# A change to a kernel

A Trainium2 kernel in raw Bass. Each change is traced through the code before it is run; then its result is given, and at the end why.

## The inputs

From the reference program:

~~~python
D_MODEL = 1024
BATCH = 1
SEQ = 256
DEPTH = 1
HEAD_DIM = 64
SWA_Q_HEADS = 8
SWA_KV_HEADS = 2
SWA_GROUP = SWA_Q_HEADS // SWA_KV_HEADS
WINDOW = 128
FOX_HEADS = 4
MLA_HEADS = 4
MLA_Q_RANK = 256
MLA_KV_RANK = 128
MLA_NOPE_DIM = 64
MLA_ROPE_DIM = 32
MLA_V_DIM = 64
ROPE_THETA = 10000.0
REL_BUCKETS = 32
REL_MAX_DIST = 128
D_FF = 2816
CONV_WIDTH = 3
Q_BLOCK = 128
EPS = 1e-6
NEG_INF = -1e30
SWA_WIDTH = SWA_Q_HEADS * HEAD_DIM
FOX_WIDTH = FOX_HEADS * HEAD_DIM
MLA_WIDTH = MLA_HEADS * MLA_V_DIM
MIX_WIDTH = SWA_WIDTH + FOX_WIDTH + MLA_WIDTH
SWA_COLS = (SWA_Q_HEADS + 2 * SWA_KV_HEADS) * HEAD_DIM
FOX_COLS = 3 * FOX_HEADS * HEAD_DIM + FOX_HEADS
MLA_COLS = MLA_Q_RANK + MLA_KV_RANK + MLA_ROPE_DIM
IN_COLS = SWA_COLS + FOX_COLS + MLA_COLS
MLA_QK_DIM = MLA_NOPE_DIM + MLA_ROPE_DIM
DEPTH_2 = 2
N_SB_HEADS = 8
N_MOBA_HEADS = 8
N_ATT_HEADS = N_SB_HEADS + N_MOBA_HEADS
ATT_W = N_ATT_HEADS * HEAD_DIM
SB_QBLOCK = 128
MOBA_BLOCK = 256
MOBA_TOPK = 3
NEG = -1e30
def setup_inputs(seed=0):
    out = dict(first_inputs(seed))
    for name, value in second_inputs(seed + 1).items():
        if name != "x":
            out[name + "_2"] = value
    return out
def setup_inputs(seed=0):
    import zlib
    import numpy as np
    out = dict(_drawn_inputs(seed))
    spreads = {}
    factors = {'swa_sinks': 3.27, 'conv_b': 2.961, 'ret_gn_2': 4.108}
    for name, (base, spread) in spreads.items():
        noise = np.random.default_rng([zlib.crc32(name.encode()), seed]).standard_normal(out[name].shape)
        drawn = base * np.exp(spread * noise) if base else spread * noise
        out[name] = __import__('jax').numpy.asarray(drawn.astype(out[name].dtype))
    for name, factor in factors.items():
        out[name] = (out[name] * factor).astype(out[name].dtype)
    return out
~~~

## The kernel

This version passes the check below. Parts that the changes do not touch are left out, as marked.

~~~python
import math
from contextlib import ExitStack
import concourse.bass as bass
import numpy as np
from concourse import mybir
F32 = mybir.dt.float32
F32R = mybir.dt.float32r
ACT = mybir.ActivationFunctionType
ALU = mybir.AluOpType
P = 128
S = 256
D = 1024
DT = D // P
FF = 2816
FT = FF // P
# ... lines 16 to 23 left out
RET_H, RET_DV = 4, 512
# ... lines 25 to 34 left out
LAT0, LAT1, KA, QA0, ROWS0, ROWS1, MLA, QA1, QF, KF = range(10)
# ... lines 36 to 43 left out
class Phase:
    def __init__(self, name, n, kt, nb, per_unit, chunk0, unit0):
        self.name, self.n, self.kt, self.nb, self.per_unit = name, n, kt, nb, per_unit
        self.chunk0, self.unit0 = chunk0, unit0
# ... lines 48 to 56 left out
    def halves(self, c):
# ... lines 58 to 60 left out
        elif self.name == "w_in" and c in (ROWS0, ROWS1):
# ... lines 62 to 70 left out
        ph = out[name] = Phase(name, n, kt, nb, per, chunk, unit)
        chunk, unit = chunk + n, unit + ph.units
    return out
PH = lay_out_phases()
ORDER = list(PH.values())
CHUNKS = sum(ph.n for ph in ORDER)
def phase_of(chunk):
    for ph in ORDER:
# ... lines 79 to 87 stand in the diff
    for at, steps_, f in ADA_STEPS:
        if at == name:
            return n + sum(f(i) for i in range(c))
        n += sum(f(i) for i in range(steps_))
# ... lines 92 to 94 left out
for _name, _n in [("pre", 8), ("qlat", 2), ("kvlat", 1), ("group", 8), ("post", 8), ("ffnpre", 8), ("conv_w", 132),
                  ("conv_b", 44), ("ffnpost", 8), ("norms2", 32), ("ada_b", 96), ("gn", 16), ("final", 8),
                  ("sinks", 8), ("fbias", 1), ("fsel", 4), ("rel", 8)]:
    COLS[_name] = (sum(v[1] for v in COLS.values()), _n)
NCOLS = sum(v[1] for v in COLS.values())
TAB1 = [("mask", 384), ("cos", S), ("sin", S), ("perm", P)]
TAB2 = [("mask", 384), ("cos", S), ("sin", S), ("perm", P), ("tri", P), ("negones", P), ("strict", 384)]
TAB3 = [("cos", S), ("sin", S), ("decay", RET_H * 384)]
ARENA = 17152
ADA0 = ARENA - 2 * CHUNK
EARLY = [("y", 2048), ("sq", 2048)]
# ... lines 106 to 108 left out
FFN = EARLY + [("u", 1024), ("g", 512), ("hid", 512)]
ATT2 = [("q", 2048), ("k", 2048), ("v", 2048)] + TAB2 + [("z", 384 * 8), ("s", 1152)]
RET = [("q", 2048), ("k", 2048), ("v", 4096)] + TAB3 + [("inner", 1536), ("t", 2048), ("sq", 1024), ("g", 2048), ("rb", S)]
# ... lines 112 to 114 left out
class Step:
    def __init__(self, j, i=None):
        self.j, self.i = j, i
    def n(self, f):
        if self.i is None:
            return f(self.j)
        by = f(self.j + UNROLL) - f(self.j)
        return self.i * by + f(self.j) if by else f(self.j)
def steps(eng, n, lead, tail, body):
    lead = min(lead, n)
    trips = (n - lead - tail) // UNROLL
    if trips < 2:
        trips = 0
    for c in range(lead):
        body(Step(c))
    if trips:
        with eng.Fori(0, trips) as i:
            for j in range(UNROLL):
                body(Step(lead + j, i))
    for c in range(lead + trips * UNROLL, n):
        body(Step(c))
NORM_GROUPS = [[8], [2, 1], [4, 2], [2], [8], [8], [8], [8], [8], [8], [8], [8]]
PRE, LATENT, GROUP, GROUP_F, POST, FFNPRE, FFNPOST, L0, L0F, L1, L1F, FINAL = range(12)
AHEAD = {FFNPRE: "up", L0: "qkv", L0F: "gu0", L1: "ret_in", L1F: "gu1"}
# ... lines 139 to 144 left out
    return sum(norm_tiles(i) for i in range(norm))
def tiles_before(norm):
    return sum(norm_tiles(i) for i in SPLITS if i < norm)
def x_before(norm):
    return sum(norm_tiles(i) for i in RESIDUALS if i < norm)
def groups_before(norm):
    return sum(len(NORM_GROUPS[i]) for i in range(norm))
def gathered_before(norm):
    return sum(additions(i, n) for i in range(norm) for n in NORM_GROUPS[i])
# ... lines 154 to 165 left out
    at = 0
# ... lines 167 to 174 left out
def build(nc, dram):
    ctx = ExitStack()
    with ctx:
# ... lines 178 to 185 left out
        hid_hi, hid_lo = sb("hid_hi", FT * S, F32R), sb("hid_lo", FT * S, F32R)
# ... lines 187 to 207 left out
        e0, a1, ff, a2, rt = parts(EARLY), parts(ATT1), parts(FFN), parts(ATT2), parts(RET, ARENA)
# ... lines 209 to 231 left out
        lin_free = [sem(f"lin_free{i}") for i in range(2)]
# ... lines 233 to 251 left out
        conv_in, conv_tap, gelu_ready, hid_ready, hid_hh, hid_tiles = (sem(n) for n in (
            "conv_in", "conv_tap", "gelu_ready", "hid_ready", "hid_hh", "hid_tiles"))
        ret_rot, ret_s, ret_inner, v_centred, ret_o, ret_sq, ret_added, ret_ssum, ret_ms, ret_root, ret_diag, ret_rbc = (
            sem(n) for n in ("ret_rot", "ret_s", "ret_inner", "v_centred", "ret_o", "ret_sq", "ret_added", "ret_ssum", "ret_ms",
                             "ret_root", "ret_diag", "ret_rbc"))
        ret_t, ret_y, ret_hh, ret_tiles = (sem(n) for n in ("ret_t", "ret_y", "ret_hh", "ret_tiles"))
        def units_done(eng, unit):
            for b in range(2):
                n = (unit + 1 - b) // 2
                if n > 0:
                    eng.wait_ge(lin_free[b], n)
        def unit_free(eng, ph, step, f):
            if ph.unit0 + f(step.j) >= 2:
                eng.wait_ge(lin_free[(ph.unit0 + f(step.j)) % 2], step.n(lambda c: (ph.unit0 + f(c)) // 2))
        def leave(ins, unit):
            return ins.then_inc(lin_free[unit % 2], 1)
# ... lines 268 to 275 left out
        NORM = {
# ... lines 277 to 290 left out
        RET_IN_AT = FT - DT
# ... lines 292 to 380 left out
        def _(sp):
            for k in (0, DT // 2):
                cut = slice(k * S, (k + DT // 2) * S)
                sp.dma_start(x[:, cut], dram["x"][:, cut]).then_inc(x_in[2 * k // DT], 16)
# ... lines 385 to 387 left out
            def load_ada(step, f):
# ... lines 389 to 391 left out
                sp.dma_start(ada_raw[slot], dram["ada"][bass.ds(step.n(lambda c: f(c) * P), P), :]).then_inc(ada_in[slot], 16)
# ... lines 393 to 401 left out
            def phase(ph):
                load = weights_of(ph)
                def one(step):
                    load(step)
                    if ph.name == "w_in" and step.j == 1:
                        sp.dma_start(cond_silu, dram["cond"]).then_inc(cond_in, 16)
                    if ph.name == "w_in" and step.j == 2:
                        sp.dma_start(arena[:, TAB1_AT:TAB1_AT + dram["tab1"].shape[1]], dram["tab1"]).then_inc(tab1_in, 16)
                    for m in range(ada_here(ph.name, step.j)):
                        load_ada(step, lambda c, m=m: ada_before(ph.name, c) + m)
# ... lines 412 to 417 left out
                    steps(sp, ph.n, *((6, 1) if ph.name == "gu0" else (4, 0)), one)
# ... lines 419 to 426 left out
            for k in (0, DT // 2):
                sp.wait_ge(x_tiles, x_before(FINAL) + k + DT // 2)
                cut = slice(k * S, (k + DT // 2) * S)
                sp.dma_start(dram["out"][:, cut], e0["y"][:, cut]).then_inc(y_out, 16)
            sp.wait_ge(y_out, 32)
        @block.gpsimd
        def _(pool):
            added = [0]
            def add_squares(i):
                sq, k0 = NORM[i][1], 0
                for n in NORM_GROUPS[i]:
                    acc = sq[:, k0 * S:(k0 + 1) * S]
                    for k in range(k0 + 1, k0 + 1 + additions(i, n)):
                        pool.wait_ge(sq_ready, scaled_before(i) + k + 1)
                        if k > k0 + 1:
# ... lines 442 to 444 left out
                    k0 += n
            def hidden(step):
                j = step.j
                at, cut = S * (j % 2), bass.ds(step.n(lambda c: c * S), S)
                hid = ff["hid"][:, at:at + S]
                pool.wait_ge(gelu_ready, step.n(lambda c: c + 1))
                nc.gpsimd.tensor_tensor(hid, ff["u"][:, 2 * at + S:2 * at + 2 * S], ff["g"][:, at:at + S], ALU.mult)\
# ... lines 452 to 464 stand in the diff
                    for b in range(2):
                        nc.gpsimd.tensor_tensor(settled_tile(c, b), settled_tile(c, b), rbc_copy, ALU.mult)\
                            .then_inc(settled, 1)
            for i in range(len(NORM_GROUPS)):
# ... lines 469 to 475 stand in the diff
                        nc.gpsimd.tensor_tensor(rt["sq"][:, 0:512], rt["sq"][:, 0:512], rt["sq"][:, 512:1024], ALU.add)\
                            .then_inc(ret_added, 1)
                if i == FFNPRE:
                    steps(pool, PH["up"].n, 2, 1, hidden)
        @block.scalar
        def _(act):
# ... lines 482 to 486 left out
            def hi(chunk, step=None, ph=None, ahead=None):
                if chunk >= CHUNKS or chunk in SPLIT_AHEAD.values() and ahead is None:
                    return
                of, c = phase_of(chunk)
                at = (lambda f: f(chunk)) if step is None else (lambda f: step.n(lambda c: f(ph.chunk0 + c + 1)))
                act.wait_ge(raw_in[chunk % RAW_SLOTS], at(lambda k: 16 * (k // RAW_SLOTS + 1)))
                for half, (a, b) in enumerate(of.halves(c)):
                    if ahead in (0, 1) and half != ahead:
                        continue
                    if chunk >= SPLIT_SLOTS:
                        before, cb = phase_of(chunk - SPLIT_SLOTS)
                        used = 1 if b <= before.halves(cb)[0][1] else 2
                        act.wait_ge(half_done, at(lambda k: 2 * (k - SPLIT_SLOTS) + used))
                    nc.scalar.activation(w_hi[chunk % SPLIT_SLOTS][:, a:b], raw[chunk % RAW_SLOTS][:, a:b], ACT.Copy)\
                        .then_inc(hi_ready, 1)
# ... lines 502 to 510 left out
            def round_tile(i, k):
                _, _, tmp, _, shift, dst, _ = NORM[i]
                cut = slice(k * S, (k + 1) * S)
                act.wait_ge(t_ready, scaled_before(i) + k + 1)
                if shift(k) is None:
                    ins = nc.scalar.activation(dst[:, cut], tmp[:, cut], ACT.Copy)
                else:
                    ins = nc.scalar.activation(dst[:, cut], tmp[:, cut], ACT.Identity, bias=shift(k))
                ins.then_inc(hh_ready, 1)
# ... lines 520 to 540 left out
            def exp_head(n, base, a, sink):
                hs = head_stats(n)
                s = three_of(a["s"], n)
                act.wait_ge(scores_read, base + n + 1)
# ... lines 545 to 581 left out
            act.wait_ge(lin_free[0], 1)
            act.wait_ge(lin_free[1], 1)
# ... lines 584 to 628 left out
            nc.scalar.activation(a, a, ACT.Exp, scale=-1.0).then_inc(f_in, 1)
# ... lines 630 to 663 left out
            def copy_units(ph, norm):
                per = ph.per_unit
                def leave_unit(step):
# ... lines 667 to 669 left out
                    cut = bass.ds(step.n(lambda c: ((c + 1) // per - 1) * w), w)
                    bank = lin[(ph.unit0 + u) % 2][:, 0:w]
                    nc.scalar.activation(NORM[norm][1][:, cut], bank, ACT.Square).then_inc(sq_ready, w // S)
# ... lines 673 to 704 left out
            def conv_start(step):
# ... lines 706 to 709 left out
                for s in range(2):
                    ins = nc.scalar.activation(
                        ff["u"][:, 512 * (j % 2) + S * s:512 * (j % 2) + S * s + S],
                        lin[(ph.unit0 + j) % 2][:, S * s:S * s + S], ACT.Identity,
                        scale=at_col(step.n(lambda c: cw + 88 + 2 * (c - 1) + s)),
                        bias=at_col(step.n(lambda c: cb + 2 * (c - 1) + s)))
                ins.then_inc(conv_in, 1)
            def gelu(step):
                j = step.j - 2
                act.wait_ge(lin_free[(ph.unit0 + j) % 2], step.n(lambda c: (ph.unit0 + c - 2) // 2 + 1))
# ... lines 720 to 722 left out
            def round_hid(step, lag, unit0=None):
                j = step.j - lag
                if unit0 is None:
                    act.wait_ge(hid_ready, step.n(lambda c: c - lag + 1))
                else:
                    act.wait_ge(lin_free[(unit0 + j) % 2], step.n(lambda c: (unit0 + c - lag) // 2 + 1))
                nc.scalar.activation(hid_hi[:, bass.ds(step.n(lambda c: (c - lag) * S), S)],
                                     ff["hid"][:, S * (j % 2):S * (j % 2) + S], ACT.Copy).then_inc(hid_hh, 1)
# ... lines 731 to 768 left out
            def qkv_unit(c):
                finished(ph, c)
                bank = lin[(ph.unit0 + c) % 2]
                if c == 0:
                    act.wait_ge(h_tiles, tiles_before(L0F))
# ... lines 774 to 801 left out
            def square_unit(ph, norm, unit, step=Step(0)):
                at = (lambda f: f(unit)) if step.i is None else (lambda f: step.n(lambda c: f(c // 2 - 2)))
                act.wait_ge(lin_free[(ph.unit0 + unit) % 2], at(lambda u: (ph.unit0 + u) // 2 + 1))
                w = DT // ph.units * S
                cut = bass.ds(at(lambda u: u * w), w)
                if norm in DEFERRED:
                    for b in range(w // S):
                        k = at(lambda u: u * (w // S) + b)
                        nc.scalar.activation(z_cut(norm, k, 0), x[:, bass.ds(k * S, S)], ACT.Identity, scale=gains(norm, k))\
                            .then_inc(z_hh, 1)
                nc.scalar.activation(NORM[norm][1][:, cut], x[:, cut], ACT.Square).then_inc(sq_ready, w // S)
            def round_shift(i, part=0):
                act.wait_ge(gain_ready, (L0, L0F, L1, L1F).index(i) + 1)
                nc.scalar.activation(z_shift(i, 0, part), shifts(i, part), ACT.Copy).then_inc(z_shift_hi, 1)
            def leave_first(ph, c):
                act.wait_ge(half_done, 2 * (ph.chunk0 + c + 1))
                for b in range(2):
                    nc.scalar.activation(settled_chunk(c)[:, b * ZW:(b + 1) * ZW], start_banks[c][b][:, 0:ZW], ACT.Copy)\
                        .then_inc(first_left, 1)
            def start_deferred(i):
                ph = PH[AHEAD[i]]
# ... lines 823 to 833 stand in the diff
            base = HEADS1
            for n in range(HEADS2):
                exp_head(n, base, a2, None)
# ... lines 837 to 839 left out
                if n:
                    act.wait_ge(trans, base + n)
# ... lines 842 to 847 left out
            act.wait_ge(trans, base + n)
# ... lines 849 to 861 left out
            square_unit(ph, L0F, 3)
            hi(SPLIT_AHEAD[L0F], ahead=1)
            start_deferred(L0F)
            def swiglu(ph):
                def silu(step):
                    j = step.j - 1
                    act.wait_ge(half_done, step.n(lambda c: 2 * (ph.chunk0 + c)))
                    nc.scalar.activation(ff["g"][:, S * (j % 2):S * (j % 2) + S], lin[(ph.unit0 + j) % 2][:, 0:S], ACT.Silu)\
                        .then_inc(gelu_ready, 1)
                def step_(step):
                    if step.i is None and step.j < 3:
                        return
                    hi(ph.chunk0 + step.j + 1, step if step.i is not None else None, ph)
                    silu(step)
                    round_hid(step, 1, ph.unit0)
                def silu_settled(c):
                    act.wait_ge(settled, 4 * deferred_before(L0F if ph.name == "gu0" else L1F) + 2 * c + 1)
# ... lines 879 to 885 stand in the diff
                steps(act, ph.n, 4, 1, step_)
                silu(Step(ph.n))
                round_hid(Step(ph.n), 1, ph.unit0)
            def down(ph, norm):
                def one(step):
                    hi(ph.chunk0 + step.j + 1, step if step.i is not None else None, ph)
                    if step.i is None and step.j == 0 and norm in DEFERRED:
                        round_shift(norm)
                    if step.j >= 4 and step.j % 2 == 0:
                        square_unit(ph, norm, step.j // 2 - 2, step)
                steps(act, ph.n, 4, 1, one)
                square_unit(ph, norm, DT - 2)
                if norm in SPLIT_AHEAD:
                    hi(SPLIT_AHEAD[norm], ahead=0)
                warm_root(norm)
                square_unit(ph, norm, DT - 1)
            swiglu(PH["gu0"])
# ... lines 903 to 926 left out
            def ret_round(h):
                for m in range(2):
                    act.wait_ge(ret_y, 2 * h + m + 1)
# ... lines 930 to 936 stand in the diff
                    ret_unit(c - 1)
                if at_squares(c) is not None:
                    ret_squares(at_squares(c))
# ... lines 940 to 947 left out
            for c in range(ph.n):
                hi(ph.chunk0 + c + 1)
                if c == 0:
                    round_shift(L1F)
# ... lines 952 to 966 left out
        def _(pe):
# ... lines 968 to 977 left out
            def by_feature(ph, step, first_tiles=None, rhs=None, k0=lambda c: 0, midway=None, free=True):
                j = step.j
                f = lambda c: (c + ph.per_unit) // ph.per_unit - 1
                whi, wlo = weights(ph.chunk0 + j, step, ph)
                if j % ph.per_unit == 0 and free:
                    unit_free(pe, ph, step, f)
                bank = lin[(ph.unit0 + f(j)) % 2]
                r_hi, r_lo = rhs or (h_hi, h_lo)
                blocks = ph.nb * ph.kt
                cut2 = ph.halves(j)[1][0] // P
                order = [(b, k) for b in range(ph.nb) for k in range(ph.kt)]
                if first_tiles is not None:
                    order.sort(key=lambda o: o[1])
                half_at = 0
                for n, (b, k) in enumerate(order):
                    if midway and n == blocks // 2:
                        midway()
                    at = b * ph.kt + k
                    if at >= cut2 and half_at == 0:
                        half_at = 1
                        second_half(ph, step)
                    if first_tiles is not None and b == 0:
                        pe.wait_ge(first_tiles[0], first_tiles[1] + k + 1)
                    cut = slice(at * P, at * P + P)
                    t = slice((k0(j) + k) * S, (k0(j) + k + 1) * S)
                    first = n == 0 if first_tiles is not None else k == 0
                    ins = three(bank[:, b * S:(b + 1) * S], (whi[:, cut], wlo[:, cut]), r_hi[:, t], r_lo[:, t],
                                start=first and j % ph.per_unit == 0,
                                stop=(k == ph.kt - 1 and j % ph.per_unit == ph.per_unit - 1))
                    if at in (cut2 - 1, blocks - 1):
                        ins.then_inc(half_done, 1)
# ... lines 1009 to 1035 left out
            def sums(i, wait=0, bank=tra[1]):
                sq, k0, added = NORM[i][1], 0, gathered_before(i)
# ... lines 1038 to 1076 left out
            def score_head(n, base, head):
                out = sco[n % 2]
                if n >= 2:
                    pe.wait_ge(scores_read, base + n - 1)
# ... lines 1081 to 1088 left out
            def turn_head(n, base, a):
                s = three_of(a["s"], n)
                pe.wait_ge(probs, base + n + 1)
                if n >= 2:
                    pe.wait_ge(trans_out, base + n - 1)
# ... lines 1094 to 1107 left out
            def softmax_heads(heads, base, a, pair0, scored=0):
                for n in range(scored, 2):
                    score_head(n, base, heads[n])
                for n in range(len(heads) + 1):
# ... lines 1112 to 1115 left out
                    if n:
                        pe.wait_ge(trans_out, base + n)
                        values(n - 1, two(a["pT"], n - 1), heads[n - 1]["v"], pair0 + (n - 1) // 2)
            def bank_free(unit):
                if unit >= 2:
                    pe.wait_ge(lin_free[unit % 2], unit // 2)
                return lin[unit % 2]
            def features(ph, c, bank, nb, kt, rhs=(h_hi, h_lo), first_tiles=None, hooks={}, whole=True):
# ... lines 1124 to 1128 left out
                for n, (b, k) in enumerate(order):
# ... lines 1130 to 1137 left out
                    cut, t = slice(at * P, at * P + P), slice(k * S, (k + 1) * S)
# ... lines 1139 to 1163 left out
            def score_pair(p):
# ... lines 1165 to 1168 left out
                last = len(ways[0]) - 1
# ... lines 1170 to 1227 left out
            up, wide = 2 * 384, 384
# ... lines 1229 to 1248 left out
            latent(1, 1, up, (2,), P).then_inc(mla_units, 1)
# ... lines 1250 to 1316 left out
            for b in range(DT):
                if b == DT // 2:
                    second_half(ph, Step(4))
                for k in range(2):
                    cut = slice((2 * b + k) * P, (2 * b + k + 1) * P)
# ... lines 1322 to 1330 left out
            def start_chunk(ph, c, i, hooks={}):
# ... lines 1332 to 1336 left out
                for n, (b, k) in enumerate(order):
# ... lines 1338 to 1345 left out
                    cut = slice(at * P, at * P + P)
# ... lines 1347 to 1350 left out
            def deferred_phase(name, i, sums_at, rhs=None, k0=lambda c: 0):
# ... lines 1352 to 1356 left out
                for c in (2, 3):
                    pe.wait_ge(lin_free[(ph.unit0 + c) % 2], (ph.unit0 + c) // 2 - 1)
# ... lines 1359 to 1367 left out
            def down_phase(name, base):
                ph = PH[name]
                def one(step):
                    if step.i is None and step.j < 2:
                        pe.wait_ge(hid_tiles, base + HALF * (step.j + 1))
                    by_feature(ph, step, rhs=(hid_hi, hid_lo), k0=lambda c: HALF * (c % 2))
# ... lines 1374 to 1425 left out
            for c in range(ph.n):
                by_feature(ph, Step(c), (o_tiles, 0) if c == 0 else None)
            pe.wait_ge(scores_read, HEADS1 + HEADS2)
            swiglu_phase("gu0", L0F, 10)
            down_phase("dn0", FT)
            ret_rhs, ret_at = (hid_hi, hid_lo), RET_IN_AT
            deferred_phase("ret_in", L1, 8, ret_rhs, lambda c: ret_at)
            ph = PH["ret_in"]
# ... lines 1434 to 1440 stand in the diff
                    for d in range(2):
                        t = (2 * h + d) * S
                        ins = nc.tensor.matmul(out[:, a:b], rt["k"][:, t + kt * P:t + kt * P + P], rt["q"][:, t + kt * P:t + S],
# ... lines 1444 to 1458 left out
            def ret_sums(h):
                pe.wait_ge(ret_inner, RET_H)
# ... lines 1461 to 1466 left out
            def ret_spread(h):
                if h:
                    pe.wait_ge(ret_t, h)
                for r in range(2):
                    pe.wait_ge(ret_diag, 2 * h + r + 1)
                    ins = nc.tensor.matmul(ret_rbc_of(h)[:, r * P:(r + 1) * P], ones[:, 0:P], diag[:, r * P:(r + 1) * P],
                                           start=True, stop=True)
                ins.then_inc(ret_rbc, 1)
            for c in range(4, ph.n):
                sums_of = (lambda h=at_sums(c): ret_sums(h)) if at_sums(c) is not None else None
                if ph.row(c):
                    by_wide_row(ph, c, sums_of, ret_rhs, ret_at)
                else:
                    by_feature(ph, Step(c), midway=sums_of, rhs=ret_rhs, k0=lambda c: ret_at)
                if c in AT_SCORES:
                    ret_scores(AT_SCORES[c])
                if at_spread(c) is not None:
                    ret_spread(at_spread(c))
                if at_values(c) is not None:
                    ret_values(at_values(c))
            ph = PH["ret_o"]
            for c in range(ph.n):
                by_feature(ph, Step(c), (ret_tiles, 0) if c == 0 else None, rhs=(hid_hi, hid_lo))
            swiglu_phase("gu1", L1F, 8)
            down_phase("dn1", 2 * FT)
            norm(FINAL)
        @block.vector
        def _(dve):
# ... lines 1495 to 1499 left out
            tt, stt, ts = nc.vector.tensor_tensor, nc.vector.scalar_tensor_tensor, nc.vector.tensor_scalar
            def lo(chunk, step=None, ph=None, ahead=None):
                if chunk >= CHUNKS or chunk in SPLIT_AHEAD.values() and ahead is None:
                    return
                of, c = phase_of(chunk)
                at = (lambda f: f(chunk)) if step is None else (lambda f: step.n(lambda c: f(ph.chunk0 + c + 1)))
                s = chunk % SPLIT_SLOTS
                for half, (a, b) in enumerate(of.halves(c)):
                    if ahead in (0, 1) and half != ahead:
                        continue
                    dve.wait_ge(hi_ready, at(lambda k: 2 * k + half + 1))
                    tt(w_lo[s][:, a:b], raw[chunk % RAW_SLOTS][:, a:b], w_hi[s][:, a:b].bitcast(F32), ALU.subtract)\
                        .then_inc(split_ready, 1)
# ... lines 1513 to 1531 left out
            def scale_tile(i, k):
                src, _, tmp, gain_ = NORM[i][:4]
                cut = slice(k * S, (k + 1) * S)
# ... lines 1535 to 1543 left out
            def tiles_of(i):
                _, _, tmp, _, shift, hi_, lo_ = NORM[i]
                def rest_of(k):
                    cut = slice(k * S, (k + 1) * S)
                    dve.wait_ge(hh_ready, tiles_before(i) + k + 1)
                    if shift(k) is None:
                        ins = tt(lo_[:, cut], tmp[:, cut], hi_[:, cut].bitcast(F32), ALU.subtract)
                    else:
                        ins = stt(lo_[:, cut], tmp[:, cut], shift(k), hi_[:, cut].bitcast(F32), ALU.add, ALU.subtract)
                    ins.then_inc(h_tiles, 1)
# ... lines 1554 to 1559 left out
            def norm_residual(i):
                rstd(i)
                dve.wait_ge(rbc_ready, i + 1)
                for q in range(DT // 2 + 1):
                    if q < DT // 2:
                        y = v3(e0["y"][:, 2 * q * S:2 * (q + 1) * S], 2)
                        tt(y, y, over(rbc, 2), ALU.mult).then_inc(t_ready, 2)
                    if q:
                        cut = slice(2 * (q - 1) * S, 2 * q * S)
                        dve.wait_ge(t_ready, scaled_before(i) + 2 * q)
                        tt(x[:, cut], x[:, cut], e0["y"][:, cut], ALU.add).then_inc(x_tiles, 2)
# ... lines 1571 to 1581 left out
            def pieces(name, step):
                for m in range(ada_here(name, step.j)):
                    piece(step, lambda c, m=m: ada_before(name, c) + m)
# ... lines 1585 to 1595 left out
            tt(sq[:, 0:S], sq[:, 0:S], sq[:, S:2 * S], ALU.add).then_inc(pre_added, 1)
            norm_h(PRE, lambda: lo(0))
            def rotary(n, tile, cos, sin, nt):
# ... lines 1599 to 1603 left out
                tt(tile, tile, tmp, ALU.add).then_inc(rot_done, 1)
            ROT_BANK = [tra[0], side] + att + att
            ROT_TMP = [a1["f_q"], a1["f_k"]] + [a2["rot"]] * 4
            def score_head(n, base, head, a):
                hs = head_stats(n)
                s, out = three_of(a["s"], n), sco[n % 2]
                dve.wait_ge(scores, base + n + 1)
                if n >= 3:
                    dve.wait_ge(trans, base + n - 2)
# ... lines 1613 to 1617 left out
            def weigh_head(n, base, head, a):
                hs = head_stats(n)
                s = three_of(a["s"], n)
                dve.wait_ge(exps, base + n + 1)
# ... lines 1622 to 1734 left out
            ph = PH["up"]
            cw = COLS["conv_w"][0]
            def taps(step):
# ... lines 1738 to 1740 left out
                for back in (1, 2):
                    for s in range(2):
                        u = ff["u"][:, 512 * (j % 2) + S * s:512 * (j % 2) + S * s + S]
                        w = cols[:, bass.ds(step.n(lambda c: cw + 44 * (2 - back) + 2 * (c - 1) + s), 1)]
# ... lines 1745 to 1747 left out
                        if back == 1:
                            ins.then_inc(conv_tap, 1)
                ins.then_inc(lin_free[(ph.unit0 + j) % 2], 1)
# ... lines 1751 to 1763 stand in the diff
                    lo(ph.chunk0 + c + 1, step if step.i is not None else None, ph)
                if 1 <= c <= ph.n:
                    taps(step)
                if c < ph.n:
                    pieces(ph.name, step)
            steps(dve, ph.n, 2, 1, up_step)
            up_step(Step(ph.n))
            lo(PH["down"].chunk0 + 1)
            ph = PH["down"]
            def down_step(ph, step, out):
                if step.j or step.i is not None or out is not None:
                    lo(ph.chunk0 + step.j + 1, step if step.i is not None else None, ph)
                if out is not None and step.j >= 2 and step.j % 2 == 0:
                    out(Step(step.j - 1, step.i))
                pieces(ph.name, step)
            steps(dve, ph.n, 4, 1, lambda s: down_step(ph, s, None))
            lo(SPLIT_AHEAD[L0], ahead=0)
# ... lines 1781 to 1790 left out
            def shift_rest(i, part=0):
                dve.wait_ge(z_shift_hi, z_parts_before(i) + part + 1)
                tt(z_shift(i, 1, part), shifts(i, part), z_shift(i, 0, part).bitcast(F32), ALU.subtract).then_inc(z_shift_lo, 1)
            def z_rest(i, ph, unit, step=Step(0)):
                at = (lambda f: f(unit)) if step.i is None else (lambda f: step.n(lambda c: f(c // 2 - 2)))
                w = DT // ph.units
                for b in range(w):
                    k = at(lambda u: u * w + b)
                    dve.wait_ge(z_hh, at(lambda u: DT * deferred_before(i) + u * w + b + 1))
                    stt(z_cut(i, k, 1), x[:, bass.ds(k * S, S)], gains(i, k), z_cut(i, k, 0).bitcast(F32), ALU.mult, ALU.subtract)\
                        .then_inc(z_tiles, 1)
            def norm_deferred(i):
                ph = PH[AHEAD[i]]
                lo(SPLIT_AHEAD[i], ahead=0)
                lo(SPLIT_AHEAD[i], ahead=1)
# ... lines 1806 to 1808 left out
                def scale(k):
                    cut = slice(k * S, (k + 1) * S)
                    stt(tmp[:, cut], x[:, cut], gain_(k), rbc_copy, ALU.mult, ALU.mult).then_inc(t_ready, 1)
                def rest_of(k):
                    cut = slice(k * S, (k + 1) * S)
# ... lines 1814 to 1825 stand in the diff
                    u = (step.j + 1) // ph.per_unit - 1
                    dve.wait_ge(half_done, step.n(lambda c: 2 * (ph.chunk0 + c + 1)))
                    for b in range(w):
                        k = lambda c, b=b: ((c + 1) // ph.per_unit - 1) * w + b
                        xk = x[:, bass.ds(step.n(lambda c: k(c) * S), S)]
                        gate = mod[:, bass.ds(step.n(lambda c: 48 * layer + 8 * which + k(c)), 1)]
# ... lines 1832 to 1838 left out
            def stick_mask(n):
                dve.wait_ge(z_ready, n + 1)
                tt(of_head(a2["z"], n), stick_bank(n), a2["strict"], ALU.add).then_inc(z_masked, 1)
# ... lines 1842 to 1849 left out
            def stick_rest(n):
                dve.wait_ge(z_sum, n + 1)
                tt(of_head(a2["z"], n), stick_bank(n), of_head(a2["z"], n), ALU.add).then_inc(z_sticks, 1)
# ... lines 1853 to 1875 left out
            for c in range(ph.n):
                lo(ph.chunk0 + c + 1)
                if c == 0:
                    shift_rest(L0F)
                if c:
                    out(Step(c - 1))
                if c >= 2:
                    z_rest(L0F, ph, c - 2)
            z_rest(L0F, ph, 2)
            out(Step(ph.n - 1))
            z_rest(L0F, ph, 3)
            norm_deferred(L0F)
            def swiglu(ph, base, i):
                def one(step):
                    c = step.j
                    if step.i is None and c < 3:
                        return
                    if c < ph.n:
# ... lines 1894 to 1915 stand in the diff
                    if step.j >= 2 and step.j % 2 == 0:
# ... lines 1917 to 1922 stand in the diff
                steps(dve, ph.n, 4, 1, one)
                if i is not None:
                    z_rest(i, ph, DT - 2)
                out(Step(ph.n - 1))
                if i is not None:
                    z_rest(i, ph, DT - 1)
            swiglu(PH["gu0"], FT, L0F)
            down(PH["dn0"], 0, L1)
            norm_deferred(L1)
            ph = PH["ret_in"]
            dve.wait_ge(tab3_in, 16)
            def ret_rotary(c):
                bank = v3(lin[(ph.unit0 + c) % 2][:, :], 2)
                to = v3(rt["q" if c < 4 else "k"][:, c % 4 * 512:c % 4 * 512 + 512], 2)
# ... lines 1937 to 1944 stand in the diff
                    leave(ins, ph.unit0 + c)
                else:
                    dve.wait_ge(half_done, 2 * (ph.chunk0 + c + 1))
                    link(tt(to, bank, over(rt["cos"], 2), ALU.mult))
                    leave(tt(rot, bank, over(rt["sin"], 2), ALU.mult), ph.unit0 + c)
                dve.wait_ge(lin_free[(ph.unit0 + c) % 2], (ph.unit0 + c) // 2 + 1)
                tt(to[:, 0, :], to[:, 0, :], rot[:, 1, :], ALU.subtract)
                tt(to[:, 1, :], to[:, 1, :], rot[:, 0, :], ALU.add).then_inc(ret_rot, 1)
            def ret_decay(h):
                dve.wait_ge(ret_s, h + 1)
                tt(rt["inner"][:, h * 384:(h + 1) * 384], sco[h % 2][:, 0:384], rt["decay"][:, h * 384:(h + 1) * 384], ALU.mult)\
                    .then_inc(ret_inner, 1)
            def ret_centre(h):
# ... lines 1958 to 1960 left out
                for r in range(2):
                    v = v3(rt["v"], 2)[:, r, h * RET_DV:(h + 1) * RET_DV]
                    ins = ts(v, v, mean[:, r:r + 1], None, ALU.subtract)
# ... lines 1964 to 1975 left out
            def ret_scale(h):
# ... lines 1977 to 1980 left out
                for m in range(2):
                    dve.wait_ge(ret_o, 2 * h + m + 1)
                    t = rt["t"][:, D * (h % 2) + 512 * m:D * (h % 2) + 512 * m + 512]
                    ins = tt(v3(t, 2), v3(ret_bank(h)[m][:, :], 2), over(rt["rb"], 2), ALU.mult)
                ins.then_inc(ret_t, 1)
            def ret_gate(h):
# ... lines 1987 to 1989 left out
                for m in range(2):
                    units_done(dve, ph.unit0 + 16 + 2 * h + m + 1)
                    for f in (2 * m, 2 * m + 1):
                        cut = slice(f * S, (f + 1) * S)
                        ins = stt(t[:, cut], t[:, cut], col("gn", 4 * h + f), g[:, cut], ALU.mult, ALU.mult)
                    ins.then_inc(ret_y, 1)
                for m in range(2):
# ... lines 1997 to 2009 stand in the diff
                    ret_centre(at_centre(c))
                if at_rstd(c) is not None:
# ... lines 2012 to 2018 left out
            gain(L1F)
            for c in range(ph.n):
                lo(ph.chunk0 + c + 1)
                if c == 0:
                    shift_rest(L1F)
# ... lines 2024 to 2090 left out
def lay_out(i):
# ... lines 2092 to 2100 left out
    def mixed_chunks(name, w):
        def chunk(c):
# ... lines 2103 to 2105 left out
            cut = w[:, 256 * c:256 * c + 256]
# ... lines 2107 to 2119 left out
    w_in = [blocks(m[:, :256]), blocks(np.concatenate([m[:, 256:384], np.tile(m[:, 384:416], (1, 4))], 1)),
# ... lines 2121 to 2141 left out
    at = [D * part + D // 2 * kind for kind in range(2) for part in range(2)]
# ... lines 2143 to 2188 left out
~~~

## The check

Each version is built for the chip and then run in the instruction-level simulator with its race detector on. The run must end, and the outputs must be finite and agree with the reference within bounds. A version can fail by a data race, a semaphore race, a deadlock, NaN or inf, wrong values, a read of memory that it has not written, or a refusal by the build. The simulator fills memory that was never written with NaN and refuses most reads of bytes that still belong to an earlier tile.

## Change 1, to the kernel above

~~~diff
--- before.py
+++ after.py
@@ -79,9 +79,9 @@
         if chunk < ph.chunk0 + ph.n:
             return ph, chunk - ph.chunk0
 ADA_PIECES = 24
-ADA_STEPS = [("w_in", 10, lambda c: int(c in (KA, QA0))), ("up", 22, lambda c: c % 2), ("down", 16, lambda c: c % 2),
+ADA_STEPS = [("w_in", 10, lambda c: int(c in (KA, QA0))), ("up", 22, lambda c: c % 2), ("down", 16, lambda c: int(c % 2 or c in (0, 2))),
              ("qkv", 12, lambda c: int(c < 5)),
-             ("gu0", 22, lambda c: int(c >= 4 and (c % 2 or c in (4, 18, 20)))), ("dn0", 16, lambda c: int(c % 2 or c in (0, 2)))]
+             ("gu0", 22, lambda c: int(c >= 4 and (c % 2 or c in (4, 18, 20)))), ("dn0", 16, lambda c: c % 2)]
 ADA_AT = {name: f for name, _, f in ADA_STEPS}
 def ada_before(name, c):
     n = 0
@@ -452,13 +452,21 @@
                     .then_inc(hid_ready, 1)
                 pool.wait_ge(hid_hh, step.n(lambda c: c + 1))
                 nc.gpsimd.tensor_tensor(hid_lo[:, cut], hid, hid_hi[:, cut].bitcast(F32), ALU.subtract).then_inc(hid_tiles, 1)
+            def remainder(base):
+                def one(step):
+                    j = step.j
+                    pool.wait_ge(hid_hh, step.n(lambda c: base + c + 1))
+                    cut = bass.ds(step.n(lambda c: c * S), S)
+                    nc.gpsimd.tensor_tensor(hid_lo[:, cut], ff["hid"][:, S * (j % 2):S * (j % 2) + S], hid_hi[:, cut].bitcast(F32),
+                                            ALU.subtract).then_inc(hid_tiles, 1)
+                return one
             pool.wait_ge(band_ready, 1)
             pool.dma_start(dram["band"], band).then_inc(band_out, 16)
             pool.wait_ge(band_out, 16)
             pool.dma_start(dram["band_rows"], dram["band_repeat"]).then_inc(band_out, 16)
             pool.wait_ge(band_out, 32)
             pool.dma_start(v3(a1["bias"], 8), dram["band_skew"]).then_inc(bias_in, 16)
-            def settle(i, ph):
+            def settle(i):
                 pool.wait_ge(rbc_copied, deferred_before(i) + 1)
                 for c in range(DEFERRED_CHUNKS):
                     pool.wait_ge(first_left, 4 * deferred_before(i) + 2 * c + 2)
@@ -469,7 +477,9 @@
                 if i != PRE:
                     add_squares(i)
                 if i in DEFERRED:
-                    settle(i, PH[AHEAD[i]])
+                    settle(i)
+                if i in (L0F, L1F):
+                    steps(pool, FT, 2, 0, remainder(FT if i == L0F else 2 * FT))
                 if i == L1:
                     for h in range(RET_H):
                         pool.wait_ge(ret_sq, 2 * h + 2)
@@ -823,11 +833,16 @@
                 root(i)
                 act.wait_ge(rbc_ready, i + 1)
                 nc.scalar.activation(rbc_copy, rbc, ACT.Copy).then_inc(rbc_copied, 1)
-                leave_first(ph, 0)
-                for k in range(DT):
+                hi(ph.chunk0 + 2, ahead=0)
+                round_tile(i, 0)
+                round_tile(i, 1)
+                hi(ph.chunk0 + 2, ahead=1)
+                for k in range(2, DT):
                     round_tile(i, k)
-                    if k in (2, 3):
-                        hi(ph.chunk0 + 2, ahead=k - 2)
+                    if k in (3, 4):
+                        hi(ph.chunk0 + 3, ahead=k - 3)
+                    if k == 5:
+                        leave_first(ph, 0)
                 leave_first(ph, 1)
             round_pair(0, PAIRS1)
             round_pair(1, PAIRS1 + 1)
@@ -879,7 +894,6 @@
                     nc.scalar.activation(ff["g"][:, S * c:S * c + S], settled_tile(c, 0), ACT.Silu, bias=shift_sum(c, 0))\
                         .then_inc(gelu_ready, 1)
                 silu_settled(0)
-                hi(ph.chunk0 + 3)
                 round_hid(Step(1), 1, ph.unit0)
                 silu_settled(1)
                 round_hid(Step(2), 1, ph.unit0)
@@ -930,7 +944,7 @@
                     t = (4 * h + 2 * m) * S
                     y = rt["t"][:, D * (h % 2) + 512 * m:D * (h % 2) + 512 * m + 512]
                     nc.scalar.activation(hid_hi[:, t:t + 512], y, ACT.Copy).then_inc(ret_hh, 1)
-            for c in range(2, ph.n + 1):
+            for c in range(3, ph.n + 1):
                 if c < ph.n:
                     hi(ph.chunk0 + c + 1)
                 if c > 8:
@@ -1434,7 +1448,7 @@
             rv = v3(rt["v"], 2)
             def ret_scores(h):
                 out = sco[h % 2]
-                pe.wait_ge(ret_rot, 4 + h + 1)
+                pe.wait_ge(ret_rot, 2 * RET_H)
                 if h >= 2:
                     pe.wait_ge(ret_inner, h - 1)
                 for kt, (a, b) in enumerate(((0, S), (S, 384))):
@@ -1751,13 +1765,8 @@
             def product(step, lag, base, up):
                 j = step.j - lag
                 dve.wait_ge(gelu_ready, step.n(lambda c: base + c - lag + 1))
+                dve.wait_ge(hid_tiles, step.n(lambda c: base + c - lag - 1))
                 return tt(ff["hid"][:, S * (j % 2):S * (j % 2) + S], up, ff["g"][:, S * (j % 2):S * (j % 2) + S], ALU.mult)
-            def rest(step, lag, base):
-                j = step.j - lag
-                dve.wait_ge(hid_hh, step.n(lambda c: base + c - lag + 1))
-                cut = bass.ds(step.n(lambda c: (c - lag) * S), S)
-                tt(hid_lo[:, cut], ff["hid"][:, S * (j % 2):S * (j % 2) + S], hid_hi[:, cut].bitcast(F32), ALU.subtract)\
-                    .then_inc(hid_tiles, 1)
             def up_step(step):
                 c = step.j
                 if c < ph.n:
@@ -1814,12 +1823,18 @@
                     dve.wait_ge(hh_ready, tiles_before(i) + k + 1)
                     stt(lo_[:, cut], tmp[:, cut], shift(k), hi_[:, cut].bitcast(F32), ALU.add, ALU.subtract).then_inc(h_tiles, 1)
                 scale(0)
-                for k in range(DT):
+                scale(1)
+                lo(ph.chunk0 + 2, ahead=0)
+                rest_of(0)
+                for k in range(1, DT):
                     if k + 1 < DT:
                         scale(k + 1)
                     rest_of(k)
-                    if k in (2, 3):
-                        lo(ph.chunk0 + 2, ahead=k - 2)
+                    if k == 1:
+                        lo(ph.chunk0 + 2, ahead=1)
+                    if k == 5:
+                        lo(ph.chunk0 + 3, ahead=0)
+                lo(ph.chunk0 + 3, ahead=1)
             def residual_units(ph, layer, which):
                 w = 2 // ph.per_unit if ph.nb == 2 else 1
                 def out(step):
@@ -1894,22 +1909,21 @@
                         lo(ph.chunk0 + c + 1, step if step.i is not None else None, ph)
                     bank = (ph.unit0 + c - 1) % 2
                     product(step, 1, base, lin[bank][:, S:2 * S]).then_inc(lin_free[bank], 1)
-                    rest(step, 1, base)
                     if c < ph.n:
                         pieces(ph.name, step)
-                lo(ph.chunk0 + 3)
                 for c in range(DEFERRED_CHUNKS):
                     dve.wait_ge(gelu_ready, base + c + 1)
                     dve.wait_ge(settled, 4 * deferred_before(i) + 2 * c + 2)
                     leave(stt(ff["hid"][:, S * c:S * c + S], settled_tile(c, 1), shift_sum(c, 1), ff["g"][:, S * c:S * c + S],
                               ALU.add, ALU.mult), ph.unit0 + c)
-                    rest(Step(c + 1), 1, base)
                 steps(dve, ph.n, 6 if ph.name == "gu0" else 4, 1, one)
                 one(Step(ph.n))
             def down(ph, layer, i=None):
                 out = residual_units(ph, layer, 5)
                 def one(step):
-                    pieces(ph.name, step)
+                    last = step.i is None and step.j == ph.n - 1
+                    if last:
+                        pieces(ph.name, step)
                     lo(ph.chunk0 + step.j + 1, step if step.i is not None else None, ph)
                     if i is not None and step.i is None and step.j == 0:
                         shift_rest(i)
@@ -1917,6 +1931,8 @@
                         out(Step(step.j - 1, step.i))
                     if i is not None and step.j >= 4 and step.j % 2 == 0:
                         z_rest(i, ph, step.j // 2 - 2, step)
+                    if not last:
+                        pieces(ph.name, step)
                 dve.wait_ge(ada_out, ADA_PIECES * (layer + 1))
                 if i is not None:
                     gain(i)
@@ -1937,8 +1953,8 @@
                 rot = v3(rt["rot"], 2)
                 if c < DEFERRED_CHUNKS:
                     dve.wait_ge(settled, 4 * deferred_before(L1) + 2 * c + 2)
-                    if c:
-                        dve.wait_ge(ret_rot, c)
+                    dve.wait_ge(ret_rot, sum(n.index(c) + sum(len(m) for a, m in ROTATE_AT.items() if a < at)
+                                             for at, n in ROTATE_AT.items() if c in n))
                     for by, out_ in (("cos", to), ("sin", rot)):
                         for b in range(2):
                             ins = stt(out_[:, b, :], settled_tile(c, b), shift_sum(c, b), rt[by], ALU.add, ALU.mult)
@@ -1997,13 +2013,12 @@
                     to = slice((4 * h + 2 * m) * S, (4 * h + 2 * m) * S + 512)
                     dve.wait_ge(ret_hh, 2 * h + m + 1)
                     tt(hid_lo[:, to], t[:, 512 * m:512 * m + 512], hid_hi[:, to].bitcast(F32), ALU.subtract).then_inc(ret_tiles, 2)
-            for c in range(2, ph.n + 1):
+            ROTATE_AT = {3: (2,), 4: (3,), 5: (4, 0), 6: (5,), 7: (6, 1), 8: (7,)}
+            for c in range(3, ph.n + 1):
                 if c < ph.n:
                     lo(ph.chunk0 + c + 1)
-                if c == 2:
-                    ret_rotary(0)
-                if 1 <= c <= 8:
-                    ret_rotary(c - 1)
+                for n in ROTATE_AT.get(c, ()):
+                    ret_rotary(n)
                 if c in AT_DECAY:
                     ret_decay(AT_DECAY[c])
                 if at_centre(c) is not None:
~~~

### Trace

1. Hunks in order.
 - `ADA_STEPS`: "down" goes from 8 to 10 pieces and "dn0" from 10 to 8. Touches `ada_raw` slots, `ada_in`, `ada_out`.
 - Pool: new `remainder(base)` writes `hid_lo`, reads `ff["hid"]` and `hid_hi`, waits `hid_hh`, increments `hid_tiles`. `settle` loses an argument. `remainder` runs after `settle` for L0F and L1F.
 - ACT `start_deferred`: `hi(chunk0+2)` moves earlier, `hi(chunk0+3)` moves in, `leave_first(ph, 0)` moves to k == 5.
 - ACT swiglu drops `hi(chunk0+3)`; the ACT ret_in loop starts at 3.
 - PE `ret_scores` waits `ret_rot` for `2 * RET_H` = 8.
 - DVE `product` gains a `hid_tiles` wait; `rest` is removed with its `hid_hh` wait.
 - DVE `norm_deferred`: `lo` halves move, `lo(chunk0+3)` moves in.
 - DVE swiglu drops `rest` and `lo(chunk0+3)`; `down` moves `pieces` later, except on the last step.
 - DVE `ret_rotary`: new `ret_rot` wait; the ret_in loop follows `ROTATE_AT`, so rotaries 0 and 1 run late.

2. Ada count. Old: 2 + 11 + 8 + 5 + 12 + 10 = 48. New: 2 + 11 + 10 + 5 + 12 + 8 = 48. In gu0 the odd steps 5..21 give 9, and 4, 18, 20 give 3. The irregular steps 0 and 2 of "down" fall in the lead of 4, so `step.n` stays linear in the loop. At the start of dn0, 40 pieces are through, above the 24 that `ada_out` is waited for. The total closes.

3. Does moving `pieces` after `lo` in dn0 lock SP and DVE? The body of `load_ada` is partly left out. If it has two slots, the piece of odd step c needs the piece of step c-4 consumed. DVE at step c needs raw chunk c+1, which SP loads after the ada piece of step c. That chain goes back four steps each time, so no cycle appears.

4. Is the new Pool remainder ordered? Tile t is written by DVE into slot t % 2, rounded by ACT (`hid_hh`), then read by Pool after `hid_hh >= base + t + 1`. For reuse, `product` at step c writes tile t = c-1, and must follow Pool's read of tile c-3, which is `hid_tiles >= base + c - 2`. The new line waits `base + c - lag - 1` = base + c - 2. At c = 3 that is base + 1 (tile 0 done); at c = 22 it is base + 20 (tile 19 done). The slot is safe, and ACT's read is covered as well, because Pool counts only after `hid_hh`. The Pool subtract has SBUF operands only, so PSUM is not involved. Tiles 0 and 1 are written by the deferred stt into slots last read as `hid` tiles one FFN earlier, and PE's `down_phase` waits `hid_tiles` for those reads. Nothing is left open there.

5. ACT against DVE in the deferred norm. ACT runs: hi(2,h0), round 0, round 1, hi(2,h1), round 2, round 3, hi(3,h0), round 4, hi(3,h1), round 5, leave 0, round 6, round 7, leave 1. DVE runs: scale 0, scale 1, lo(2,h0), rest 0, scale 2, rest 1, lo(2,h1), then scale and rest up to k = 5, lo(3,h0), and lo(3,h1) at the end. Each `lo` waits `hi_ready >= 2k + half + 1`, and the `hi` order remains chunk 2 then 3, half 0 then 1. Each round tile k has its scale issued before DVE blocks on it. `hi` of chunk 3 may wait `half_done` of an earlier chunk of PE. The values of SPLIT_SLOTS and RAW_SLOTS are left out, as is part of `deferred_phase`. On the printed lines no wait points forward.

6. Dropped splits. In swiglu, `one` and `step_` at c = 3 start with chunk0+4, and in ret_in both loops at c = 3 take chunk0+4. With chunk0+3 done in the norm, each chunk is split once. This closes.

7. `ret_rot` waits. For n = 0, found under at = 5 as index 1: 1 + len(3) + len(4) = 3 prior rotations. For n = 1, under at = 7: 1 + (1 + 1 + 2 + 1) = 6. The order is 2, 3, 4, 0, 5, 6, 1, 7, so 3 and 6 match the rotations before them. `ret_rot` is consistent with the new order; `ret_scores` waiting for all 8 also fits, provided that AT_SCORES (left out) comes after them.

8. Does the other counter in `ret_rotary` survive the new order? Each rotary ends with `leave(...)`, one increment on `lin_free[(unit0 + c) % 2]`, then
 `dve.wait_ge(lin_free[(ph.unit0 + c) % 2], (ph.unit0 + c) // 2 + 1)`.
 That threshold is the total if all units up to unit0 + c of the same parity have left. Take unit0 even, unit0 = 2m. Before ret_in `lin_free[0]` is m. In the old order rotary 0 makes it m+1 and waits m+1; rotary 2 makes it m+2 and waits m+2.
 In the new order rotary 2 is the first, at c = 3. Its `leave` takes `lin_free[0]` to m+1. Its wait asks (2m + 2)//2 + 1 = m+2. The missing increment is the `leave(ins, ph.unit0 + c)` of rotary 0, which DVE issues only at c = 5, behind this wait on the same queue. With odd unit0 = 2m+1, units 0 and 2 use `lin_free[1]`, which starts at m; the wait is (2m+3)//2 + 1 = m+2, and again only m+1 is there.

9. Could anyone else supply that increment? `leave_first` increments `first_left`, Pool's settle increments `settled`, and `start_deferred` is printed whole without a `lin_free`. PE's waits for chunks 2 and 3, `(ph.unit0 + c) // 2 - 1`, show that units 0 and 1 are not yet freed then. In gu0 it is likewise DVE's `leave` that frees units 0 and 1, and there in order. No printed line frees unit 0 of ret_in apart from rotary 0.

10. A second cycle lies behind it. PE's chunk 4 goes through `by_feature` with `free=True`, so `unit_free` wants `lin_free >= (unit0 + 4)//2` = m+2, which needs both rotary 0 and rotary 2. DVE places rotary 4 before rotary 0 at c = 5, and rotary 4 waits `half_done` of chunk 4. So even without the wait in step 8, PE waits for DVE and DVE for PE.

11. Weighing. The remainder move, the split moves and the ada shift close on the printed lines. The rotary reorder leaves DVE in rotary 2 waiting for m+2 at a count of m+1, on every schedule, before any output is stored. Nothing racy or numerically wrong was found before that point. The forecast is that the run stops in the ret_in phase with DVE waiting for ever on `lin_free`.

Verdict before the run: it deadlocks (chance of passing: 4 in 100).

### Result

The version deadlocked.

~~~text
DeadlockException: Deadlock detected!
simulate(): machine quiescent with 59 timeline(s) still parked — deadlock:
  core 0 I-11137: parked on SemWait { wait: SyncWait { sync_type: semaphore, id: 120, ant_name: Some("lin_free1"), wait_mode: sem_ge_imm, wait_value: Some(47), wait_reg: None }, receive_overhead_ns: 7 }
  core 0 I-11848: parked on SemWait { wait: SyncWait { sync_type: semaphore, id: 116, ant_name: Some("split_ready"), wait_mode: sem_ge_reg, wait_value: None, wait_reg: Some("SP_tmp_538") }, receive_overhead_ns: 0 }
  core 0 I-2532: parked on SemWait { wait: SyncWait { sync_type: semaphore, id: 117, ant_name: Some("half_done"), wait_mode: sem_ge_imm, wait_value: Some(223), wait_reg: None }, receive_overhead_ns: 8 }
[cut]
~~~

## Trying a fix

Steps 8 and 10: `lin_free1` at 47 matches m+2 with m = 45 and odd `unit0`, for DVE's rotary 2 and PE's chunk 4; the cut message names no engine. DVE must count leaves in `ROTATE_AT` order; PE's chunks 4 and 5 must not count delayed rotaries.

~~~diff
--- before.py
+++ after.py
@@ -1492,5 +1492,7 @@
                     by_wide_row(ph, c, sums_of, ret_rhs, ret_at)
                 else:
-                    by_feature(ph, Step(c), midway=sums_of, rhs=ret_rhs, k0=lambda c: ret_at)
+                    if c < 6:
+                        pe.wait_ge(lin_free[(ph.unit0 + c) % 2], (ph.unit0 + c) // 2 - 1)
+                    by_feature(ph, Step(c), midway=sums_of, rhs=ret_rhs, k0=lambda c: ret_at, free=c >= 6)
                 if c in AT_SCORES:
                     ret_scores(AT_SCORES[c])
@@ -1964,5 +1966,6 @@
                     link(tt(to, bank, over(rt["cos"], 2), ALU.mult))
                     leave(tt(rot, bank, over(rt["sin"], 2), ALU.mult), ph.unit0 + c)
-                dve.wait_ge(lin_free[(ph.unit0 + c) % 2], (ph.unit0 + c) // 2 + 1)
+                turn = [n for m in ROTATE_AT.values() for n in m if n % 2 == c % 2].index(c)
+                dve.wait_ge(lin_free[(ph.unit0 + c) % 2], (ph.unit0 + c % 2) // 2 + turn + 1)
                 tt(to[:, 0, :], to[:, 0, :], rot[:, 1, :], ALU.subtract)
                 tt(to[:, 1, :], to[:, 1, :], rot[:, 0, :], ALU.add).then_inc(ret_rot, 1)
~~~

Leaves now count as 2, 4, 0, 6 and 3, 5, 1, 7. PE's chunks 4 and 5 need only rotaries 2 and 3, the first leaves of their parities; chunks 6 and 7 keep the full counts, which rotaries 0 and 1 supply in time. The risks are the left-out `AT_SCORES` and `AT_DECAY`, since scores wait for all eight rotations, and the place of the settled tiles, which now live longer. The patched counts close, so a pass is likelier. Chance of passing: 77 in 100.

The patched version passed the check.

The check's pass confirms the new counts in the simulator; it does not show what either edit does alone, and the patched version was not run on a chip. The patch cures the fault and keeps the whole order of `ROTATE_AT`. It leaves some order unneeded: chunks 6 and 7 still wait for rotaries 0 and 1 too, though their banks need only rotaries 4 and 5. That `ph.row(c)` is false for chunks 4 and 5 was a likely reading of a left-out line.

## Why change 1 failed

The rule, from the code, is that a semaphore threshold must be reachable by increments that do not stand behind the wait, either on its own queue or through what another engine waits for. Before the change the rotaries ran 0 to 7, so the count computed from a unit's index was also the count of leaves made by then. A chip would hang too: the Trainium skill's page "Debugging Trainium Hangs" lists unsatisfiable semaphore waits.

The trace in hindsight. The forecast before the run was right. Steps 8 and 10 decided it, and both hold: the first found the cycle within DVE, the second the one between PE and DVE. The patched version changes both waits. Steps 5 and 7 left `SPLIT_SLOTS`, `RAW_SLOTS` and `AT_SCORES` open, and step 3 assumed two `ada_raw` slots, because those lines are left out. The patched version leaves those parts of the change as they are and passes, so none of them stops the run in the simulator. Step 9 rested on `start_deferred` as printed.

To carry over. When work is reordered on an engine, recompute every semaphore threshold derived from the item's index, both in that engine's own waits and in the producer's buffer-free waits, by the new order of increments.
